# Adaptive-norm sparse attention and convolution, key-retrieved experts, then two gated attention layers

A Trainium2 kernel in raw Bass, and a series of changes to it. Each change is traced through the code, then its result is given.

The kernel keeps 256 tokens as `xT` in SBUF and runs a first block of indexed attention, gated convolution and retrieved experts, then `LAYERS` = 2 further layers inside a `Fori` loop on each engine. `sp` streams weights through the four-slot `wring`, the matrix engine multiplies rounded high and low parts into PSUM banks, and `act`, `dve` and `pool` between them evacuate, normalise, mask and split. For the experts, `pool` issues 256 gathers from `peer_uv`, each of one row per partition, into 14 `pair(n)` slots while `dve` forms dot products and `act` forms gates and diagonal weights. Constants and masks are made once, and per-layer data such as `lcol`, `sink` and `wsT` are loaded once; all are read later. All order between engines comes from explicit semaphore waits, with `Chain` counting steps that an engine must wait for on its own results.

## The inputs

The reference program's inputs, by name, type and shape:

~~~text
x: float32 [1, 256, 1024]
c: float32 [1, 1024]
norm1_w: float32 [1024]
norm2_w: float32 [1024]
w_ada: float32 [1024, 6144]
b_ada: float32 [6144]
w_in: float32 [1024, 3656]
q_norm_w: float32 [64]
k_norm_w: float32 [64]
conv_w: float32 [3, 512]
conv_b: float32 [512]
attn_out_norm_w: float32 [512]
conv_out_norm_w: float32 [512]
w_out: float32 [1024, 1024]
peer_wq: float32 [1024, 2048]
peer_subkeys: float32 [8, 2, 128, 128]
peer_u: float32 [16384, 1024]
peer_v: float32 [16384, 1024]
w_in_2: float32 [2, 1024, 4864]
b_in_2: float32 [2, 4864]
attn_sinks_2: float32 [2, 8]
gmlp_ln_g_2: float32 [2, 512]
gmlp_ln_b_2: float32 [2, 512]
w_spatial_2: float32 [2, 4, 128, 128]
b_spatial_2: float32 [2, 4, 128]
w_branch_attn_2: float32 [2, 512, 1024]
w_branch_gmlp_2: float32 [2, 512, 1024]
w_out_2: float32 [2, 1024, 1024]
b_out_2: float32 [2, 1024]
ln_g_2: float32 [2, 1024]
ln_b_2: float32 [2, 1024]
~~~

## The kernel

This version passes the check below. Parts that the changes do not touch are left out, as marked.

~~~python
from collections import namedtuple
from contextlib import ExitStack
import concourse.bass as bass
from concourse import mybir
ALU = mybir.AluOpType
ACT = mybir.ActivationFunctionType
AX = mybir.AxisListType.X
F32 = mybir.dt.float32
F32R = mybir.dt.float32r
I32 = mybir.dt.int32
U32 = mybir.dt.uint32
P = 128
T = 256
NT = T // P
D = 1024
KC = D // P
HEADS, DH = 8, 64
HC = HEADS * DH // P
TOPK = 64
IDX_SCALE = (64 ** -0.5) * (8 ** -0.5)
ATT_SCALE = DH ** -0.5
EXPERT_HEADS, KEYS, PICKS = 8, 128, 16
LAYERS = 2
ALPHA = (2 * LAYERS) ** 0.25
RMS_EPS, LN_EPS = 1e-6, 1e-5
LOW = -3.0e38
MASKED = -1.0e30
RING = 4
PRING = 4
WUNIT = KC * 256
WPIECE = KC * P
ADA_RING = 5
UNIT_0_AFTER = 12
ADA_TILES = 6 * D // P
SLOTS, LOW_SLOTS = 14, 6
PAIRS = SLOTS - LOW_SLOTS
AHEAD = 2
EXPERTS = 4
N1W, N2W, B_ADA, CONV_W, CONV_B, ATT_W, CNV_W, Q_W, K_W, COLS = 0, 8, 16, 64, 76, 80, 84, 88, 89, 90
BQ, BK, BUG, BZG, BZA, BGA, BGG, BOUT, LNG, LNB, LCOLS = 0, 4, 5, 9, 13, 17, 25, 33, 41, 49, 57
RV, RVG, RSP, LROWS = 0, 128, 640, 1152
def halves(name, n=512, chunks=KC, width=256):
    return [(name, at, min(width, n - at), chunks) for at in range(0, n, width)]
# ... lines 44 to 47 left out
MIX_UNITS = len(UNITS_1)
def queries_of(h):
    return ("wq", h * 2 * KEYS, 2 * KEYS, KC)
def keys_of(h):
    return ("sub", h * 2 * KEYS, 4 * KEYS, 1)
# ... lines 53 to 66 left out
ADA_AFTER = {3: range(16, 21), 6: (21, 22), 7: (23, 24), 8: (25, 26), 9: (27, 28), 18: range(29, 40), 22: range(40, 48)}
# ... lines 68 to 73 left out
def ada_column(n):
    return n if n >= 2 * KC else n // 2 + (KC if n % 2 == 0 else 0)
def starts(units):
    at = [0]
    for _, _, width, chunks in units:
        at.append(at[-1] + width * chunks)
    return at
AT_1, AT_2 = starts(UNITS_1), starts(UNITS_2)
GROUP = 4
LAYER_STEPS = 32
# ... lines 84 to 93 left out
LAST_PICK = NT * EXPERT_HEADS * PICKS - 1
LOW_PICKS = LAST_PICK // SLOTS * SLOTS
assert LAST_PICK % SLOTS < PAIRS
GROUPS_BEFORE = [0]
for g in range(NT * EXPERT_HEADS):
    GROUPS_BEFORE.append(GROUPS_BEFORE[-1] + len(groups_of(g)))
def head1(h):
    return 2 * (h % 4) + h // 4
class Chain:
    def __init__(self, eng, sem, spare=None):
        self.eng, self.sem, self.base, self.n, self.spare = eng, sem, 0, 0, spare
    def mark(self, ins):
        self.n += 1
        ins.then_inc(self.sem, 1)
    def wait(self, back=0):
        self.eng.wait_ge(self.sem, self.base + self.n - back)
        if self.spare is not None:
            self.eng.sem_inc(self.spare)
    def link(self, ins):
        self.mark(ins)
        self.wait()
    def enter(self, i, per):
        self.start = self.base + self.n
        self.base, self.n, self.per = i * per + self.start, 0, per
    def leave(self, trips):
        assert self.n == self.per, (self.n, self.per)
        self.base, self.n, self.spare = self.start + trips * self.per, 0, None
def build(nc, a, out):
    ctx = ExitStack()
    with ctx:
        def sb(name, shape, dt=F32):
            return ctx.enter_context(nc.sbuf_tensor(name, shape, dt))
        def sem(name):
            return ctx.enter_context(nc.semaphore(name))
        wring = sb("wring", [P, RING, WUNIT])
        with ExitStack() as rounded_parts:
            whi, wlo = [rounded_parts.enter_context(nc.sbuf_tensor(n, [P, PRING, WPIECE], F32R)) for n in ("whi", "wlo")]
            xh, xl = [rounded_parts.enter_context(nc.sbuf_tensor(n, [P, KC, T], F32R)) for n in ("xh", "xl")]
        low_pairs = sb("low_pairs", [P, LOW_SLOTS, 2 * D])
        rows = sb("rows", [P, PAIRS, 2 * D])
        xT = sb("xT", [P, KC, T])
        hT = sb("hT", [P, KC, T])
        work = sb("work", [P, 8192])
        wsT = sb("wsT", [P, LAYERS * 4, P])
        pq = sb("pq", [P, 2, 2, T])
        sink = sb("sink", [P, LAYERS, HEADS])
        cols = sb("cols", [P, COLS])
        lcol = sb("lcol", [P, LAYERS, LCOLS])
        mod = sb("mod", [P, 48])
        gain = sb("gain", [P, KC])
        eps = sb("eps", [P, 2])
        ident = sb("ident", [P, P])
        ones = sb("ones", [P, P])
        mean = sb("mean", [P, P])
        blk = sb("blk", [P, P])
        rstd = sb("rstd", [P, T])
        smax = sb("smax", [P, NT, HEADS])
        ssum = sb("ssum", [P, NT, HEADS])
        ssink = sb("ssink", [P, NT, HEADS])
        warm = sb("warm", [P, 1])
        ystat = sb("ystat", [P, NT, 2])
        top8 = sb("top8", [P, NT, 8])
        bn = sb("bn", [P, NT, 6])
        mv = sb("mv", [P, NT, 2])
        flat = rows[:, :, :].rearrange("p r d -> p (r d)")
        class Area:
            def __init__(self, ap, at=0):
                self.ap, self.at = ap, at
            def take(self, n):
                self.at += n
                assert self.at <= self.ap.shape[1]
                return self.ap[:, self.at - n:self.at]
        r1 = Area(flat)
        ada = r1.take(ADA_RING * D).rearrange("p (s d) -> p s d", s=ADA_RING)
# ... lines 168 to 185 left out
        yaT = iqT
        relu = p_buf
        w2 = Area(work[:, :])
        w2.take(4096)
        s_all = w2.take(NT * EXPERT_HEADS * 2 * KEYS).rearrange("p (g k) -> p g k", k=2 * KEYS)
        w3 = Area(work[:, :])
        diag = w3.take(PICKS * P).rearrange("p (j q) -> p j q", q=P)
        s_left = w3.take(2 * KEYS).rearrange("p (s k) -> p s k", s=2)
        half_top = w3.take(2 * PICKS).rearrange("p (s k) -> p s k", s=2)
        half_idx = w3.take(2 * PICKS).bitcast(U32).rearrange("p (s k) -> p s k", s=2)
        combo = w3.take(PICKS * PICKS)
        combo_left = w3.take(PICKS * PICKS)
        top = w3.take(PICKS)
        pos = w3.take(PICKS).bitcast(U32)
        place = w3.take(2 * PICKS).bitcast(U32).rearrange("p (s k) -> p s k", s=2)
        hit = w3.take(2 * PICKS * PICKS).rearrange("p (s k n) -> p s k n", s=2, n=PICKS)
        picked = w3.take(2 * PICKS).rearrange("p (s k) -> p s k", s=2)
        expert = [w3.take(PICKS).bitcast(I32) for _ in range(EXPERTS)]
        negtop = w3.take(1)
        gate = [w3.take(PICKS) for _ in range(EXPERTS)]
        gate_sum = [w3.take(1) for _ in range(EXPERTS)]
        gate_inv = [w3.take(1) for _ in range(EXPERTS)]
        dots = [w3.take(PICKS) for _ in range(2)]
        act_dots = [w3.take(PICKS) for _ in range(2)]
        weight = [w3.take(PICKS) for _ in range(2)]
        assert w3.at <= 4096
        count16 = sb("count16", [P, PICKS], I32)
        def pair(n):
            k = n % SLOTS
            return rows[:, k, :] if k < PAIRS else low_pairs[:, k - PAIRS, :]
        r4 = Area(flat)
        qT = r4.take(HC * T).rearrange("p (c t) -> p c t", t=T)
        kT = r4.take(T)
        v2 = r4.take(NT * P).rearrange("p (n f) -> p n f", n=NT)
        vg = r4.take(NT * 512).rearrange("p (n f) -> p n f", n=NT)
        p2 = r4.take(HEADS * (P + T))
        p2_buf = [p2[:, 0:HEADS * P], p2[:, HEADS * P:]]
        pt2 = r4.take(HEADS * (P + T))
        pt2_buf = [pt2[:, 0:HEADS * P], pt2[:, HEADS * P:]]
        za = r4.take(HC * T).rearrange("p (c t) -> p c t", t=T)
        ug = r4.take(HC * T).rearrange("p (c t) -> p c t", t=T)
        zg = r4.take(HC * T).rearrange("p (c t) -> p c t", t=T)
        ytok2 = r4.take(NT * 512).rearrange("p (n f) -> p n f", n=NT)
        sgg = p2[:, 0:KC * T].rearrange("p (c t) -> p c t", t=T)
        brow = r4.take(LAYERS * LROWS)[0:1].rearrange("o (l n) -> o l n", l=LAYERS)
        ya2T = qT
        sga = hT
        w4 = Area(work[:, :])
        xb = w4.take(KC * T).rearrange("p (c t) -> p c t", t=T)
        res = w4.take(KC * T).rearrange("p (c t) -> p c t", t=T)
        bias8 = w4.take(HEADS * T).rearrange("p (h k) -> p h k", k=T)
        sq2 = pt2[:, 0:KC * T].rearrange("p (c t) -> p c t", t=T)
        lnv = w4.take(LAYERS * 2 * 512).rearrange("p (l k f) -> p l k f", l=LAYERS, k=2)
        distance = rstd[:, :].bitcast(I32)
        def full(ap):
            return ap.bitcast(F32)
        pj = ctx.enter_context(nc.psum_tensor("pj", [P, 2, 512], F32))
        aux = ctx.enter_context(nc.psum_tensor("aux", [P, 6, 512], F32))
        peer_sum = [aux[:, 2 + 2 * t:4 + 2 * t, :].rearrange("p b n -> p (b n)") for t in range(NT)]
        h2_tok = [pj[:, :, :].rearrange("p b n -> p (b n)"), aux[:, 0:2, :].rearrange("p b n -> p (b n)")]
        x_loaded, c_loaded, cols_loaded, par_loaded = sem("x_loaded"), sem("c_loaded"), sem("cols_loaded"), sem("par_loaded")
        w_loaded = [sem(f"w_loaded{s}") for s in range(RING)]
        ada_loaded = [sem(f"ada_loaded{s}") for s in range(ADA_RING)]
        ada_used = sem("ada_used")
        pool_chain, dve_chain, act_chain = sem("pool_chain"), sem("dve_chain"), sem("act_chain")
        pool_spare, dve_spare, sp_spare = sem("pool_spare"), sem("dve_spare"), sem("sp_spare")
        const_ready = sem("const_ready")
        c_silu = sem("c_silu")
        squares = sem("squares")
        sums = sem("sums")
        h_weighted, rstd_ready, mod_ready = sem("h_weighted"), sem("rstd_ready"), sem("mod_ready")
        std_ready = sem("std_ready")
        h_ready = sem("h_ready")
        h_scaled = sem("h_scaled")
        proj = sem("proj")
        w_hi = {"a": sem("w_hi_act"), "p": sem("w_hi_pool")}
        w_lo = {"d": sem("w_lo_dve"), "p": sem("w_lo_pool")}
        h_split, mix_hi, mix_split = sem("h_split"), sem("mix_hi"), sem("mix_split")
        xh_ready, x_split = sem("xh_ready"), sem("x_split")
        y_hi, y_split, merged_hi, merged_split = sem("y_hi"), sem("y_split"), sem("merged_hi"), sem("merged_split")
        taken_act, taken_dve = sem("taken_act"), sem("taken_dve")
        idx_raw, idx_relu, idx_score, idx_causal, keep_ready = (
            sem("idx_raw"), sem("idx_relu"), sem("idx_score"), sem("idx_causal"), sem("keep_ready"))
        qk_sq, qk_sum, qk_std, qk_ready = sem("qk_sq"), sem("qk_sum"), sem("qk_std"), sem("qk_ready")
        u_ready, conv_y, conv_sq, conv_sum, conv_std, conv_done = (
            sem("u_ready"), sem("conv_y"), sem("conv_sq"), sem("conv_sum"), sem("conv_std"), sem("conv_done"))
        def at(l, per, k):
            return k if l is None else l * per + k
        names = ("logits", "negmax", "probs", "p_turned", "p_out", "summed", "y_ready",
                 "y_sq", "y_std", "y_turned", "y_done", "sink_in", "sink_exp")
        att1 = {s: sem(f"att1_{s}") for s in names}
        att2 = {s: sem(f"att2_{s}") for s in names}
        queries, queries_out = sem("queries"), sem("queries_out")
        expert_scores, scores_out = sem("expert_scores"), sem("scores_out")
        late_loaded = sem("late_loaded")
        h2_turned = sem("h2_turned")
        routed, gate_exp, dotted, dots_act, weighted, diag_ready = (
            sem("routed"), sem("gate_exp"), sem("dotted"), sem("dots_act"), sem("weighted"), sem("diag_ready"))
        pair_loaded = [sem(f"pair_loaded{s}") for s in range(SLOTS)]
        pair_used = sem("pair_used")
        x_ready = sem("x_ready")
        bias_iota, bias_lin, bias_ready = sem("bias_iota"), sem("bias_lin"), sem("bias_ready")
        vn_ready, vn_std, vn_stat = sem("vn_ready"), sem("vn_std"), sem("vn_stat")
        mixed, yg_ready, gated = sem("mixed"), sem("yg_ready"), sem("gated")
        xb_ready = sem("xb_ready")
        means, centred, centred_sq, variances, ln_std, ln_scaled = (
            sem("means"), sem("centred"), sem("centred_sq"), sem("variances"), sem("ln_std"), sem("ln_scaled"))
        stored = sem("stored")
        BANKS_1 = [2] * 3 + [2, 1, 1] + [2] * 2 + [1] * NT + [2] * 6 + [2] * 4
        BANKS_2 = [2] * 2 + [1] * 2 + [1] * NT + [2] * 6 + [2] * 8 + [2] * 12
        OWN_1 = ["a"] * (4 + 2 + 4 + 4 + NT + 4 + 4 + 4) + ["d"] * 8
        OWN_2 = ["a"] * (4 + 1 + 1 + NT + 4 + 4 + 4 + 8 + 8) + ["d"] * 24
        M1, M2 = len(OWN_1), len(OWN_2)
        assert len(BANKS_1) % 2 == 0 and len(BANKS_2) % 2 == 0
        def seats(banks):
            out, m = [], 0
            for b, n in enumerate(banks):
                out += [(b, j, m, m + n) for j in range(n)]
                m += n
            return out
        SEATS_1, SEATS_2 = seats(BANKS_1), seats(BANKS_2)
        assert len(SEATS_1) == M1 and len(SEATS_2) == M2
        def chunk_out(m, l=None, width=T):
            b, j, _, _ = (SEATS_1 if l is None else SEATS_2)[m]
            return pj[:, b % 2, j * T:j * T + width]
        def chunk_wait(eng, m, l=None):
            if l is None:
                eng.wait_ge(proj, SEATS_1[m][3])
            else:
                eng.wait_ge(proj, l * M2 + (M1 + SEATS_2[m][3]))
        def done(units, token_major):
            n, out = 0, []
            for name, at, width, _ in units:
                for j in range(width // P):
                    if name not in token_major:
                        n += 1
# ... lines 322 to 344 left out
        def w_wait(eng, n, l=None):
            if l is None:
                eng.wait_ge(w_loaded[n % RING], 16 * (n // RING + 1))
            else:
                eng.wait_ge(w_loaded[(N1 + n) % RING], l * (16 * N2 // RING) + 16 * ((N1 + n) // RING + 1))
        def w_slot(n, l=None):
            _, _, width, chunks = (UNITS_1 if l is None else UNITS_2)[n]
            s = n % RING if l is None else (N1 + n) % RING
            return wring[:, s, 0:chunks * width].rearrange("p (k n) -> p k n", n=width)
        def parts(n, l=None):
            piece = (PIECES_1 if l is None else PIECES_2)[n]
            return [z[:, piece.place % PRING, 0:piece.chunks * P].rearrange("p (k n) -> p k n", n=P) for z in (whi, wlo)]
        def part_pairs(n):
            def at_(k, l):
                s = (PIECES_1 if l is None else PIECES_2)[n].place % PRING
                return [z[:, s:s + 2, k * P:(k + 1) * P] for z in (whi, wlo)]
            return at_
        def piece_of_unit(n, l=None):
            piece = (PIECES_1 if l is None else PIECES_2)[n]
            return w_slot(piece.unit, l)[:, :, piece.column:piece.column + P]
# ... lines 365 to 382 left out
        def split_lo(eng, who, n, l=None):
            assert (LO_1 if l is None else LO_2)[n] == who
            if l is None:
                eng.wait_ge(w_hi["a"], n + 1)
            else:
                by = HI_2[n]
                eng.wait_ge(w_hi[by], l * HI_2.count(by) + ((len(LO_1) if by == "a" else 0) + HI_2[:n + 1].count(by)))
            hi, lo = parts(n, l)
            eng.tensor_tensor(lo, piece_of_unit(n, l), full(hi), ALU.subtract).then_inc(w_lo[who], 1)
# ... lines 392 to 397 left out
        def last_piece(u, plan):
            return max(n for n, z in enumerate(plan) if z.unit == u)
        def q1(h, t):
            return qn[64 * (h // 4):64 * (h // 4) + 64, h % 4, t * P:(t + 1) * P]
        def k1(h, s):
            return kn[64 * (h // 4):64 * (h // 4) + 64, h % 4, 0:s]
        def q2(h, t):
            return qT[64 * (h // 4):64 * (h // 4) + 64, h % 4, t * P:(t + 1) * P]
        def k2(h, s):
            return kT[64 * (h // 4):64 * (h // 4) + 64, 0:s]
        def probs(buf, t, h):
            s = (t + 1) * P
            return buf[t][:, h * s:(h + 1) * s]
        def probs_T(buf, t, s):
            return buf[t][:, s * HEADS * P:(s + 1) * HEADS * P].rearrange("p (h q) -> p h q", q=P)
        def logit_bank(t, h):
            return aux[:, h // 4, (h % 4) * P:(h % 4 + 1) * P] if t == 0 else \
                aux[:, 2 + h // 2, (h % 2) * T:(h % 2 + 1) * T]
        block = ctx.enter_context(nc.Block())
        @block.sync
        def _(sp):
            sp.dma_start(xT[:, :, :], a["xT"].rearrange("c p t -> p c t")).then_inc(x_loaded, 16)
            def load_ada(n):
                if n >= ADA_RING:
                    sp.wait_ge(ada_used, n - ADA_RING + 1)
                sp.dma_start(ada[:, n % ADA_RING, :], a["w_ada"][ada_column(n)]).then_inc(ada_loaded[n % ADA_RING], 16)
            def load_unit(n):
                sp.dma_start(wring[:, n % RING, 0:AT_1[n + 1] - AT_1[n]], a["w1"][:, AT_1[n]:AT_1[n + 1]]).then_inc(w_loaded[n % RING], 16)
# ... lines 426 to 446 left out
            with sp.Fori(0, LAYERS) as l:
                for n, (name, at, width, chunks) in enumerate(UNITS_2):
# ... lines 449 to 458 left out
                    else:
                        k = last_piece(n - RING + N2, PIECES_2)
                        who = LO_2[k]
                        sp.wait_ge(w_lo[who], l * LO_2.count(who) + (LO_1.count(who) - LO_2[k + 1:].count(who)))
                    sp.dma_start(wring[:, slot, 0:width * chunks],
                                 a["w2"][bass.ds(l, 1), :, AT_2[n]:AT_2[n + 1]].rearrange("o p n -> (o p) n")).then_inc(w_loaded[slot], 16)
            sp.wait_ge(x_ready, KC * (1 + LAYERS))
            sp.dma_start(out.rearrange("c p t -> p c t"), xT[:, :, :]).then_inc(stored, 16)
            sp.wait_ge(stored, 16)
        @block.gpsimd
        def _(pool):
            chain = Chain(pool, pool_chain)
            spare = pool_spare
            pool.memset(eps[:, 0:1], RMS_EPS).then_inc(const_ready, 1)
            pool.memset(eps[:, 1:2], LN_EPS).then_inc(const_ready, 1)
            pool.memset(ones[:, :], 1.0).then_inc(const_ready, 1)
            pool.memset(mean[:, :], 1.0 / D).then_inc(const_ready, 1)
            chain.link(pool.memset(ident[:, :], 0.0))
            pool.affine_select(out=ident[:, :], in_=ident[:, :], compare_op=ALU.not_equal, fill=1.0, base=0,
                               pattern=[[-1, P]], channel_multiplier=1).then_inc(const_ready, 1)
            chain.link(pool.memset(blk[:, :], 1.0))
            pool.affine_select(out=blk[:, 0:DH], in_=blk[:, 0:DH], compare_op=ALU.is_ge, fill=0.0, base=DH - 1,
                               pattern=[[0, DH]], channel_multiplier=-1).then_inc(const_ready, 1)
            pool.affine_select(out=blk[:, DH:], in_=blk[:, DH:], compare_op=ALU.is_ge, fill=0.0, base=-DH,
                               pattern=[[0, DH]], channel_multiplier=1).then_inc(const_ready, 1)
            pool.iota(count16[:, :], pattern=[[1, PICKS]], base=0, channel_multiplier=0).then_inc(const_ready, 1)
            pool.memset(u[:, :, 0:2], 0.0).then_inc(const_ready, 1)
            pool.wait_ge(rstd_ready, 1)
            for c in range(KC):
                pool.wait_ge(h_weighted, c + 1)
                pool.tensor_tensor(hT[:, c, :], hT[:, c, :], rstd[:, :], ALU.mult).then_inc(h_scaled, 1)
            for n in range(4, 12):
                split_lo(pool, "p", n)
            for t in range(NT):
                pool.wait_ge(idx_score, t + 1)
                pool.affine_select(out=score[t], in_=score[t], compare_op=ALU.is_ge, fill=LOW, base=t * P,
                                   pattern=[[-1, (t + 1) * P]], channel_multiplier=1).then_inc(idx_causal, 1)
                split_lo(pool, "p", 12 + t)
            for n in range(14, LO_1.rindex("p") + 1):
                split_lo(pool, "p", n)
            pool.wait_ge(par_loaded, 48)
            pool.affine_select(out=wsT[:, :, :], in_=wsT[:, :, :], compare_op=ALU.is_ge, fill=0.0, base=0,
                               pattern=[[0, LAYERS * 4], [1, P]], channel_multiplier=-1).then_inc(const_ready, 1)
            base = 4 + 2 + 4 + 4 + NT
            for c in range(HC):
                pool.wait_ge(taken_act, base + 4 + c + 1)
                pool.tensor_tensor(u[:, c, 2:], u[:, c, 2:], cc[:, c, :], ALU.mult).then_inc(u_ready, 1)
            for g in range(NT * EXPERT_HEADS):
                pool.wait_ge(routed, g + 1)
                for j in range(PICKS):
                    n = g * PICKS + j
                    if n >= SLOTS:
                        pool.wait_ge(pair_used, n - SLOTS + 1)
                    pool.indirect_dma_start(
                        out=pair(n), out_offset=None, in_=a["peer_uv"],
                        in_offset=bass.IndirectOffsetOnAxis(ap=expert[g % EXPERTS][:, j:j + 1], axis=0)) \
                        .then_inc(pair_loaded[n % SLOTS], 16)
            pool.iota(distance, pattern=[[-1, T]], base=P, channel_multiplier=1).then_inc(bias_iota, 1)
            pool.wait_ge(bias_lin, HEADS)
            chain.link(pool.affine_select(out=bias8[:, :, :], in_=bias8[:, :, :], compare_op=ALU.is_ge, fill=MASKED,
                                          base=P, pattern=[[0, HEADS], [-1, T]], channel_multiplier=1))
            pool.affine_select(out=bias8[:, :, :], in_=bias8[:, :, :], compare_op=ALU.is_ge, fill=MASKED,
                               base=-1, pattern=[[0, HEADS], [1, T]], channel_multiplier=-1).then_inc(bias_ready, 1)
            pool.wait_ge(pair_used, LOW_PICKS)
            with pool.Fori(0, LAYERS) as l:
                split_hi(pool, 0, l)
                split_lo(pool, "p", 0, l)
                split_hi(pool, 3, l)
                pool.wait_ge(x_ready, l * KC + KC)
                pool.wait_ge(taken_dve, l * D2 + D1)
                pool.sem_inc(spare)
                for c in range(KC):
                    ins = pool.tensor_scalar(xb[:, c, :], xT[:, c, :], ALPHA, None, ALU.mult)
                    ins.then_inc(xb_ready, 1)
                for n in range(14, 22, 2):
                    split_hi(pool, n, l)
                for n in range(38, 58):
                    split_lo(pool, "p", n, l)
        @block.scalar
        def _(act):
            chain = Chain(act, act_chain)
            act.dma_start(cbc, a["c"].partition_broadcast(P).rearrange("p o d -> p (o d)")).then_inc(c_loaded, 16)
            act.dma_start(cols[:, :], a["cols"]).then_inc(cols_loaded, 16)
            act.wait_ge(c_loaded, 16)
            nc.scalar.activation(cbc, cbc, ACT.Silu).then_inc(c_silu, 1)
            act.wait_ge(x_loaded, 16)
            for c in range(KC):
                nc.scalar.activation(sq[:, c, :], xT[:, c, :], ACT.Square).then_inc(squares, 1)
            act.wait_ge(cols_loaded, 16)
            for c in range(KC):
                nc.scalar.activation(hT[:, c, :], xT[:, c, :], ACT.Copy, scale=cols[:, N1W + c:N1W + c + 1]).then_inc(h_weighted, 1)
            act.wait_ge(const_ready, 2)
            act.wait_ge(sums, 1)
            nc.scalar.activation(rstd[:, :], aux[:, 0, 0:T], ACT.Sqrt, bias=eps[:, 0:1], scale=1.0 / D).then_inc(std_ready, 1)
            rounded = [0]
            def round_to(n, l=None):
                for k in range(rounded[0], n):
                    if l is None or HI_2[k] == "a":
                        split_hi(act, k, l)
                rounded[0] = n
            for c in range(KC):
                if 2 * c == UNIT_0_AFTER:
                    round_to(2)
                act.wait_ge(h_scaled, c + 1)
                act.wait_ge(mod_ready, 2 * c + 2)
                for h in (xh, hT):
                    ins = nc.scalar.activation(h[:, c, :], hT[:, c, :], ACT.Identity, bias=mod[:, c:c + 1], scale=gain[:, c:c + 1])
                ins.then_inc(h_ready, 1)
            round_to(PRING)
            act.dma_start(wsT[:, :, :], a["wsT"].rearrange("g s t -> s g t")).then_inc(par_loaded, 16)
            act.dma_start(sink[:, :, :].rearrange("p l h -> p (l h)"),
                          a["sink"].partition_broadcast(P).rearrange("p o d -> p (o d)")).then_inc(par_loaded, 16)
            act.dma_start(lcol[:, :, :], a["lcol"]).then_inc(par_loaded, 16)
            taken = [0]
            def take(dst, func=ACT.Copy, l=None, width=T, sq_to=None, **kw):
                m = taken[0]
                taken[0] += 1
                chunk_wait(act, m, l)
                if sq_to is not None:
                    nc.scalar.activation(sq_to, chunk_out(m, l, width), ACT.Square).then_inc(qk_sq, 1)
                nc.scalar.activation(dst, chunk_out(m, l, width), func, **kw).then_inc(taken_act, 1)
            for c in range(4):
                take(iqT[:, c, :])
                if c % 2:
                    round_to(6 + c // 2)
            take(ikT)
            take(iw[:, :, :].rearrange("p n h -> p (n h)"), width=NT * HEADS)
            round_to(9)
            for b in range(6):
                act.wait_ge(idx_raw, b + 1)
                dst = relu[0][:, b * 512:(b + 1) * 512] if b < 2 else relu[1][:, (b - 2) * 512:(b - 1) * 512]
                nc.scalar.activation(dst, aux[:, b, :], ACT.Relu).then_inc(idx_relu, 1)
            for c in range(4):
                take(qn[:, c, :], sq_to=sq[:, c, :])
                if c % 2:
                    round_to(c + 10)
            for c in range(4):
                take(kn[:, c, :], sq_to=sq[:, 4 + c, :])
                if c % 2:
                    round_to(c + 14)
            def qk_root(n):
                for b in range(2):
                    act.wait_ge(qk_sum, 2 * n + b + 1)
                    nc.scalar.activation(sq[:, 4 * n + 2 * b:4 * n + 2 * b + 2, :].rearrange("p c t -> p (c t)"),
                                         aux[:, 2 * n + b, :], ACT.Sqrt, bias=eps[:, 0:1], scale=1.0 / DH).then_inc(qk_std, 1)
# ... lines 604 to 612 left out
            def exps(s, buf, t, l=None):
                act.wait_ge(s["negmax"], at(l, NT, t + 1))
                for h in range(HEADS):
                    nc.scalar.activation(probs(buf, t, h), probs(buf, t, h), ACT.Exp, bias=smax[:, t, h:h + 1],
                                         accum_out=ssum[:, t, h:h + 1]).then_inc(s["probs"], 1)
# ... lines 618 to 673 left out
            def score_out(h):
                act.wait_ge(expert_scores, h + 1)
                nc.scalar.copy(s_all[:, h::EXPERT_HEADS, :], aux[:, h % 2, :].rearrange("p (n k) -> p n k", n=NT)).then_inc(scores_out, 1)
            def gate_exps(g):
                act.wait_ge(routed, g + 1)
                nc.scalar.activation(gate[g % EXPERTS], top, ACT.Exp, bias=negtop, accum_out=gate_sum[g % EXPERTS]).then_inc(gate_exp, 1)
# ... lines 680 to 683 left out
                    gate_exps(h - 1)
            for g in range(NT * EXPERT_HEADS):
                for k, (first, size) in enumerate(groups_of(g)):
                    some = slice(first, first + size)
                    act.wait_ge(dotted, g * PICKS + first + size)
                    nc.scalar.activation(act_dots[g % 2][:, some], dots[g % 2][:, some], ACT.Gelu_apprx_tanh).then_inc(dots_act, 1)
                    act.wait_ge(weighted, GROUPS_BEFORE[g] + k + 1)
                    for j in range(first, first + size):
                        if g:
                            act.wait_ge(pair_used, (g - 1) * PICKS + j + 1)
                        nc.scalar.activation(diag[:, j, :], ident[:, :], ACT.Copy, scale=weight[g % 2][:, j:j + 1]).then_inc(diag_ready, 1)
                    h = g + AHEAD + 1
                    if h < EXPERT_HEADS and k == 1:
                        score_query(h)
                    if h < EXPERT_HEADS and k == 2:
                        score_out(h)
                if g + AHEAD < NT * EXPERT_HEADS:
                    gate_exps(g + AHEAD)
            act.wait_ge(pair_used, LOW_PICKS)
            act.dma_start(brow.rearrange("o l n -> o (l n)"), a["brow"]).then_inc(late_loaded, 16)
            act.wait_ge(routed, NT * EXPERT_HEADS)
            act.dma_start(lnv.rearrange("p l k f -> p (l k f)"),
                          a["lnv"].partition_broadcast(P).rearrange("p o d -> p (o d)")).then_inc(late_loaded, 16)
            def input_hi(l):
                for c in range(KC):
                    act.wait_ge(x_ready, l * KC + (c + 1))
                    nc.scalar.copy(xh[:, c, :], xT[:, c, :]).then_inc(xh_ready, 1)
            input_hi(0)
            with act.Fori(0, LAYERS) as l:
                taken[0] = 0
                def col(n):
                    return lcol[:, bass.ds(l, 1), n:n + 1].rearrange("p o n -> p (o n)")
                rounded[0] = 0
                round_to(PRING, l)
                for c in range(4):
                    take(qT[:, c, :], ACT.Identity, l, bias=col(BQ + c))
                    if c % 2:
                        round_to(c + 5, l)
                take(kT, ACT.Identity, l, bias=col(BK))
                round_to(9, l)
                take(v2[:, :, :].rearrange("p n f -> p (n f)"), ACT.Copy, l)
                round_to(10, l)
                for t in range(NT):
                    take(vg[:, t, :], ACT.Gelu, l, width=512)
                    round_to(12 + 2 * t, l)
                for c in range(4):
                    take(ug[:, c, :], ACT.Gelu, l, bias=col(BUG + c))
                    if c % 2:
                        round_to(c + 15, l)
                for t in range(NT):
                    exps(att2, p2_buf, t, l)
                for t in range(NT):
                    act.wait_ge(att2["sink_in"], l * NT + (t + 1))
                    nc.scalar.activation(ssink[:, t, :], ssink[:, t, :], ACT.Exp).then_inc(att2["sink_exp"], 1)
                for c in range(4):
# ... lines 739 to 792 left out
        def _(pe):
# ... lines 794 to 802 left out
            def by_parts(o, w, x, start=True, stop=True):
                mm(o, w[0], x[0], start=start, stop=False)
                mm(o, w[0], x[1], start=False, stop=False)
                return mm(o, w[1], x[0], start=False, stop=stop)
            def input_parts(ready, count, at=0):
                seen = set()
                def chunk_parts(k):
                    if k not in seen:
                        pe.wait_ge(ready, count(k))
                        seen.add(k)
                    return xh[:, at + k, :], xl[:, at + k, :]
# ... lines 814 to 853 left out
            def index_weights(step):
                t = step // (KC // NT)
                for k in range(NT * step - t * KC, NT * (step + 1) - t * KC):
                    mm(chunk_out(small)[:, t * HEADS:(t + 1) * HEADS], hT[:, k, t * P:(t + 1) * P], w[:, k, P:P + HEADS],
                       start=(k == 0), stop=(k == KC - 1))
# ... lines 859 to 927 left out
            def turn_h2(t):
                for c in range(KC):
                    ins = nc.tensor.transpose(h2_tok[t][:, c * P:(c + 1) * P], hT[:, c, t * P:(t + 1) * P], ident[:, :])
                ins.then_inc(h2_turned, 1)
# ... lines 932 to 977 left out
            with pe.Fori(0, LAYERS) as l:
                chunk[0], piece[0] = 0, 0
                pe.wait_ge(const_ready, 10)
                def bias_row(n, width):
                    return brow[:, bass.ds(l, 1), n:n + width].rearrange("o l n -> o (l n)")
                x = input_parts(x_split, lambda k: l * KC + (k + 1))
                whole(x, 4, l)
# ... lines 985 to 1006 left out
                for t in range(NT):
                    pe.wait_ge(vn_ready, l * NT + (t + 1))
                    for g in range(4):
                        o = aux[:, 4 + t, g * P:(g + 1) * P]
                        mm(o, vg[:, t, g * P:(g + 1) * P], wsT[:, bass.ds(l * 4 + g, 1), :].rearrange("p o t -> p (o t)"), start=True, stop=False)
                        ins = mm(o, ones[0:1, :], bias_row(RSP + g * P, P), start=False, stop=True)
                    ins.then_inc(mixed, 1)
# ... lines 1014 to 1029 left out
        def _(dve):
# ... lines 1031 to 1039 left out
            def ada_bias(lo, hi):
                dve.wait_ge(ada_used, hi)
                chain.link(v.tensor_tensor(mod[:, lo:hi], mod[:, lo:hi], cols[:, B_ADA + lo:B_ADA + hi], ALU.add))
            def ada_tiles(lo, hi):
                ada_dots(lo, hi)
                ada_bias(lo, hi)
            def part(n):
                return mod[:, n * KC:(n + 1) * KC]
# ... lines 1048 to 1057 left out
            def low_to(n, l=None):
                for k in range(lowered[0], n):
                    split_lo(dve, "d", k, l)
                lowered[0] = n
            def h_low(c):
                dve.wait_ge(h_ready, c + 1)
                v.tensor_tensor(xl[:, c, :], hT[:, c, :], full(xh[:, c, :]), ALU.subtract).then_inc(h_split, 1)
# ... lines 1065 to 1146 left out
            low_to(31)
            base = 4 + 2 + 4 + 4 + NT
            for c in range(HC):
                dve.wait_ge(taken_act, base + 8 + c + 1)
                chain.wait(back=HC - 1 - c)
                v.tensor_tensor(cc[:, c, :], cc[:, c, :], cb[:, c, :], ALU.mult).then_inc(conv_y, 1)
# ... lines 1153 to 1188 left out
            ada_tiles(5 * KC, 6 * KC)
            def flat2(ap):
                return ap.rearrange("p s k -> p (s k)")
            def top16(*lists):
                n = len(lists)
# ... lines 1194 to 1205 left out
            def route_halves(g):
                dve.wait_ge(scores_out, min(g, EXPERT_HEADS - 1) + 1)
                top16(*[(s_all[:, g, s * KEYS:(s + 1) * KEYS], s_left[:, s, :], half_top[:, s, :], half_idx[:, s, :]) for s in range(2)])
# ... lines 1209 to 1227 left out
            def route(g):
                route_halves(g)
                route_pairs(g)
                route_experts(g)
# ... lines 1232 to 1242 left out
            def join(t):
                for c in range(KC):
                    x = xT[:, c, t * P:(t + 1) * P]
                    ins = v.scalar_tensor_tensor(x, peer_sum[t][:, c * P:(c + 1) * P], mod[:, 5 * KC + c:5 * KC + c + 1], x, ALU.mult, ALU.add)
                    if t:
                        ins.then_inc(x_ready, 1)
            for g in range(AHEAD):
                route(g)
            for g in range(NT * EXPERT_HEADS):
                t, nxt = g // EXPERT_HEADS, g + AHEAD
                if g % EXPERT_HEADS == 0:
                    dve.wait_ge(h2_turned, t + 1)
                dve.wait_ge(gate_exp, g + 1)
                chain.link(v.reciprocal(gate_inv[g % EXPERTS], gate_sum[g % EXPERTS]))
                for k, (first, size) in enumerate(groups_of(g)):
                    for j in range(first, first + size):
                        dot(g, j)
                    weigh(g, k, first, size)
                    if nxt < NT * EXPERT_HEADS:
                        if k == 0:
                            route_halves(nxt)
                        if k == 1:
                            route_pairs(nxt)
                        if k == 2:
                            route_experts(nxt)
                    elif g == NT * EXPERT_HEADS - 1 and k == 2:
                        dve.wait_ge(bias_iota, 1)
                        for h in range(HEADS):
                            v.tensor_scalar(bias8[:, h, :], distance, -(2.0 ** -(h + 1)) / ATT_SCALE, None, ALU.mult).then_inc(bias_lin, 1)
                if g == EXPERT_HEADS + 1:
                    dve.wait_ge(pair_used, EXPERT_HEADS * PICKS)
                    join(0)
            dve.wait_ge(pair_used, LAST_PICK + 1)
            join(1)
            with dve.Fori(0, LAYERS) as l:
                chain.enter(l, LAYER_STEPS)
                chain.spare = spare
                def taken(n):
                    dve.wait_ge(taken_act, l * A2 + (A1 + n))
                def col(n):
                    return lcol[:, bass.ds(l, 1), n:n + 1].rearrange("p o n -> p (o n)")
                lowered[0] = 1
                def merged_low(c):
                    dve.wait_ge(merged_hi, l * KC + (c + 1))
                    v.tensor_tensor(xl[:, c, :], sga[:, c, :], full(xh[:, c, :]), ALU.subtract).then_inc(merged_split, 1)
                low_to(1, l)
                for c in range(KC):
                    dve.wait_ge(xh_ready, l * KC + (c + 1))
                    v.tensor_tensor(xl[:, c, :], xT[:, c, :], full(xh[:, c, :]), ALU.subtract).then_inc(x_split, 1)
                low_to(12, l)
                for t in range(NT):
                    taken(6 + t + 1)
                    chain.link(v.bn_stats(bn[:, t, :], vg[:, t, :]))
                    v.bn_aggr(mv[:, t, :], bn[:, t, :]).then_inc(vn_stat, 1)
                low_to(14, l)
                dve.wait_ge(bias_ready, 1)
                for t in range(NT):
                    mask_logits(att2, p2_buf, lambda t, h: bias8[:, h, (NT - 1 - t) * P:], t, l)
                    sk = sink[:, bass.ds(l, 1), :].rearrange("p o h -> p (o h)")
                    chain.link(v.tensor_tensor(smax[:, t, :], smax[:, t, :], sk, ALU.max))
                    v.tensor_scalar(smax[:, t, :], smax[:, t, :], -1.0, None, ALU.mult).then_inc(att2["negmax"], 1)
# ... lines 1304 to 1312 left out
                for t in range(NT):
                    dve.wait_ge(vn_std, l * NT + (t + 1))
                    chain.link(v.reciprocal(mv[:, t, 1:2], mv[:, t, 1:2]))
                    chain.link(v.tensor_scalar(vg[:, t, :], vg[:, t, :], mv[:, t, 0:1], mv[:, t, 1:2], ALU.subtract, ALU.mult))
                    chain.link(v.tensor_tensor(vg[:, t, :], vg[:, t, :], lnv[:, bass.ds(l, 1), 0, :].rearrange("p o f -> p (o f)"), ALU.mult))
                    v.tensor_tensor(vg[:, t, :], vg[:, t, :], lnv[:, bass.ds(l, 1), 1, :].rearrange("p o f -> p (o f)"), ALU.add) \
                        .then_inc(vn_ready, 1)
                taken(8 + 8)
# ... lines 1321 to 1366 left out
def kernel(**inputs):
# ... lines 1368 to 1377 left out
    def col(z):
        return z.reshape(-1, P).T
# ... lines 1380 to 1386 left out
    def cut(z, n, width):
        return z[..., at2[n]:at2[n] + width]
    arrays = {
# ... lines 1390 to 1405 left out
        "sink": x["attn_sinks_2"].reshape(1, -1),
        "lcol": np.stack([np.concatenate([col(z) for z in (b2[l][order], b2[l][512:640], cut(b2[l], "ug", 512), cut(b2[l], "zg", 512),
                                                           cut(b2[l], "za", 512), cut(b2[l], "ga", D), cut(b2[l], "gg", D),
                                                           x["b_out_2"][l], x["ln_g_2"][l], x["ln_b_2"][l])], 1)
# ... lines 1410 to 1413 left out
    for name, z in arrays.items():
        arrays[name] = z = np.ascontiguousarray(z)
        aps[name] = nc.dram_tensor("in_" + name, z.shape, mybir.dt.from_np(z.dtype), kind="ExternalInput").ap()
    out = nc.dram_tensor("out_T", (KC, P, T), F32, kind="ExternalOutput").ap()
# ... lines 1418 to 1421 left out
~~~

## The check

Each version is built for the chip and then run in the instruction-level simulator with its race detector on. The run must end, and the outputs must be finite and agree with the reference within bounds. A version can fail by a data race (a PSUM bank conflict among them), a semaphore race, a deadlock, NaN or inf, wrong values, a read of memory that it has not written, or a refusal by the build. The simulator fills memory that was never written with NaN and refuses most reads of bytes that still belong to an earlier tile.

## Change 1, to the kernel above

~~~diff
--- before.py
+++ after.py
@@ -210,6 +210,7 @@
         weight = [w3.take(PICKS) for _ in range(2)]
         assert w3.at <= 4096
         count16 = sb("count16", [P, PICKS], I32)
+        first_rows = sb("first_rows", [P, 1], I32)
         def pair(n):
             k = n % SLOTS
             return rows[:, k, :] if k < PAIRS else low_pairs[:, k - PAIRS, :]
@@ -291,6 +292,7 @@
         means, centred, centred_sq, variances, ln_std, ln_scaled = (
             sem("means"), sem("centred"), sem("centred_sq"), sem("variances"), sem("ln_std"), sem("ln_scaled"))
         stored = sem("stored")
+        rows_listed, lcol_loaded = sem("rows_listed"), sem("lcol_loaded")
         BANKS_1 = [2] * 3 + [2, 1, 1] + [2] * 2 + [1] * NT + [2] * 6 + [2] * 4
         BANKS_2 = [2] * 2 + [1] * 2 + [1] * NT + [2] * 6 + [2] * 8 + [2] * 12
         OWN_1 = ["a"] * (4 + 2 + 4 + 4 + NT + 4 + 4 + 4) + ["d"] * 8
@@ -483,6 +485,7 @@
                                pattern=[[0, DH]], channel_multiplier=1).then_inc(const_ready, 1)
             pool.iota(count16[:, :], pattern=[[1, PICKS]], base=0, channel_multiplier=0).then_inc(const_ready, 1)
             pool.memset(u[:, :, 0:2], 0.0).then_inc(const_ready, 1)
+            pool.iota(first_rows[:, :], pattern=[[0, 1]], base=0, channel_multiplier=1).then_inc(rows_listed, 1)
             pool.wait_ge(rstd_ready, 1)
             for c in range(KC):
                 pool.wait_ge(h_weighted, c + 1)
@@ -496,13 +499,17 @@
                 split_lo(pool, "p", 12 + t)
             for n in range(14, LO_1.rindex("p") + 1):
                 split_lo(pool, "p", n)
-            pool.wait_ge(par_loaded, 48)
+            pool.wait_ge(par_loaded, 32)
             pool.affine_select(out=wsT[:, :, :], in_=wsT[:, :, :], compare_op=ALU.is_ge, fill=0.0, base=0,
                                pattern=[[0, LAYERS * 4], [1, P]], channel_multiplier=-1).then_inc(const_ready, 1)
             base = 4 + 2 + 4 + 4 + NT
             for c in range(HC):
                 pool.wait_ge(taken_act, base + 4 + c + 1)
                 pool.tensor_tensor(u[:, c, 2:], u[:, c, 2:], cc[:, c, :], ALU.mult).then_inc(u_ready, 1)
+            pool.wait_ge(rows_listed, 1)
+            pool.indirect_dma_start(
+                out=lcol[:, :, :].rearrange("p l n -> p (l n)"), out_offset=None, in_=a["lcol"].rearrange("p l n -> p (l n)"),
+                in_offset=bass.IndirectOffsetOnAxis(ap=first_rows[:, :], axis=0)).then_inc(lcol_loaded, 16)
             for g in range(NT * EXPERT_HEADS):
                 pool.wait_ge(routed, g + 1)
                 for j in range(PICKS):
@@ -513,6 +520,7 @@
                         out=pair(n), out_offset=None, in_=a["peer_uv"],
                         in_offset=bass.IndirectOffsetOnAxis(ap=expert[g % EXPERTS][:, j:j + 1], axis=0)) \
                         .then_inc(pair_loaded[n % SLOTS], 16)
+            pool.wait_ge(lcol_loaded, 16)
             pool.iota(distance, pattern=[[-1, T]], base=P, channel_multiplier=1).then_inc(bias_iota, 1)
             pool.wait_ge(bias_lin, HEADS)
             chain.link(pool.affine_select(out=bias8[:, :, :], in_=bias8[:, :, :], compare_op=ALU.is_ge, fill=MASKED,
@@ -568,7 +576,6 @@
             act.dma_start(wsT[:, :, :], a["wsT"].rearrange("g s t -> s g t")).then_inc(par_loaded, 16)
             act.dma_start(sink[:, :, :].rearrange("p l h -> p (l h)"),
                           a["sink"].partition_broadcast(P).rearrange("p o d -> p (o d)")).then_inc(par_loaded, 16)
-            act.dma_start(lcol[:, :, :], a["lcol"]).then_inc(par_loaded, 16)
             taken = [0]
             def take(dst, func=ACT.Copy, l=None, width=T, sq_to=None, **kw):
                 m = taken[0]
@@ -708,6 +715,7 @@
                 for c in range(KC):
                     act.wait_ge(x_ready, l * KC + (c + 1))
                     nc.scalar.copy(xh[:, c, :], xT[:, c, :]).then_inc(xh_ready, 1)
+            act.wait_ge(lcol_loaded, 16)
             input_hi(0)
             with act.Fori(0, LAYERS) as l:
                 taken[0] = 0
@@ -1272,6 +1280,7 @@
                 if g == EXPERT_HEADS + 1:
                     dve.wait_ge(pair_used, EXPERT_HEADS * PICKS)
                     join(0)
+            dve.wait_ge(lcol_loaded, 16)
             dve.wait_ge(pair_used, LAST_PICK + 1)
             join(1)
             with dve.Fori(0, LAYERS) as l:
~~~

The load of `lcol` moves from a plain transfer on the Activation queue to a row gather by `pool`, indexed by `first_rows` and counted by `lcol_loaded`, and the `par_loaded` threshold becomes 32. Two things are to be checked: whether `first_rows` is fully written before the gather reads it, and whether every read of `lcol` on `act` and `dve` comes after `lcol_loaded` reaches 16.

`pool.iota(first_rows[:, :], pattern=[[0, 1]], base=0, channel_multiplier=1)` writes p into partition p, for 128 partitions, and adds 1 to `rows_listed` on completion. `pool.wait_ge(rows_listed, 1)` stands directly before the gather, so one increment meets one wait and every index is in place. Row p of `a["lcol"]`, 2 x 57 = 114 numbers, lands in partition p of `lcol`. On `par_loaded` the transfers of `wsT` and `sink` remain, 16 each, so 32 needs both in full before `affine_select` reads `wsT`.

Only the gather adds to `lcol_loaded`, and it adds 16. The Trainium skill's page "DMA: Bandwidth & Descriptors" states that only the full 16 means that all data has landed. The reads go through the functions `col` inside the `Fori` bodies. `act` waits for 16 before `input_hi(0)` and its loop, and `dve` waits for 16 before `join(1)` and its loop. The gather is issued ahead of the first `pool.wait_ge(routed, g + 1)`, so it needs nothing that follows either wait. Every read comes after the data.

Verdict: it passes the check.

Result: the version passed the check.

## Change 2, on top of change 1

~~~diff
--- before.py
+++ after.py
@@ -715,7 +715,6 @@
                 for c in range(KC):
                     act.wait_ge(x_ready, l * KC + (c + 1))
                     nc.scalar.copy(xh[:, c, :], xT[:, c, :]).then_inc(xh_ready, 1)
-            act.wait_ge(lcol_loaded, 16)
             input_hi(0)
             with act.Fori(0, LAYERS) as l:
                 taken[0] = 0
@@ -1280,7 +1279,6 @@
                 if g == EXPERT_HEADS + 1:
                     dve.wait_ge(pair_used, EXPERT_HEADS * PICKS)
                     join(0)
-            dve.wait_ge(lcol_loaded, 16)
             dve.wait_ge(pair_used, LAST_PICK + 1)
             join(1)
             with dve.Fori(0, LAYERS) as l:
~~~

The waits for `lcol_loaded` on `act` and on `dve` are removed, and the one on `pool` before the `iota` into `distance` remains. Two things are to be checked: whether `bias_iota` orders every `dve` read of `lcol` after the gather has landed, and whether the `x_ready` waits in `input_hi(0)` order every `act` read of `lcol` after it too.

`pool` passes `pool.wait_ge(lcol_loaded, 16)`, which one gather's full 16 alone can meet, and only then issues the `iota` into `distance` that adds 1 to `bias_iota`. `dve` runs `dve.wait_ge(bias_iota, 1)` in the arm `elif g == NT * EXPERT_HEADS - 1 and k == 2:`, at g = 15, before the eight products that `pool.wait_ge(bias_lin, HEADS)` counts. The reads of `lcol` on `dve` go through `col` inside `with dve.Fori(0, LAYERS) as l:`, which follows that wait on the same queue. They therefore come after the gather has landed.

`input_hi(0)` waits for `x_ready` at 1, 2, up to 8. `join(t)` adds to `x_ready` only under `if t:`, so `join(0)` adds nothing and the first eight increments are those of `join(1)`. `dve` issues `join(1)` after the loop over g, hence behind the `bias_iota` wait. The order is gather landed, `iota`, `bias_iota` at 1, `join(1)`, `x_ready`, `input_hi(0)`, and only then the loop in which `act` calls `col`. Both engines stay ordered.

Verdict: it passes the check.

Result: the version passed the check.

## Change 3, to the kernel above

~~~diff
--- before.py
+++ after.py
@@ -568,7 +568,6 @@
             act.dma_start(wsT[:, :, :], a["wsT"].rearrange("g s t -> s g t")).then_inc(par_loaded, 16)
             act.dma_start(sink[:, :, :].rearrange("p l h -> p (l h)"),
                           a["sink"].partition_broadcast(P).rearrange("p o d -> p (o d)")).then_inc(par_loaded, 16)
-            act.dma_start(lcol[:, :, :], a["lcol"]).then_inc(par_loaded, 16)
             taken = [0]
             def take(dst, func=ACT.Copy, l=None, width=T, sq_to=None, **kw):
                 m = taken[0]
~~~

The transfer of `a["lcol"]` into `lcol` on the Activation queue, which added 16 to `par_loaded`, is removed and nothing else is altered. Two things are to be checked: whether `lcol` is written by some instruction before the functions named `col` hand it to `act` and `dve`, and whether `par_loaded` can reach the 48 that `pool` waits for.

`lcol` is allocated by `sb("lcol", [P, LAYERS, LCOLS])`, and the removed line was the transfer that filled it. The functions `col` still slice it as bias operands, for example `bias=col(BQ + c)` in the `Fori` body on `act`. That memory stays unwritten, which is a fault, but those reads stand inside loops that begin after the whole expert phase. The wait on `pool` stands far ahead of them.

Two transfers now add to `par_loaded`, `wsT` and `sink`, 16 each, so it ends at 32. `pool.wait_ge(par_loaded, 48)` lacks 16 that nothing in flight will supply, and `pool` stops there. Behind that wait lie the `wsT` select, so `const_ready` stays at 9 of the 10 asked by `pe.wait_ge(const_ready, 10)`; the four products that raise `u_ready`, which stays at 0; all 256 row gathers; and the `iota` that raises `bias_iota`. `dve.wait_ge(bias_iota, 1)` cannot pass, `join(1)` never runs, and `sp` can never see `x_ready` at 24. The engines halt for good.

Verdict: it deadlocks.

Result: the version deadlocked.

~~~text
DeadlockException: Deadlock detected!
simulate(): machine quiescent with 66 timeline(s) still parked — deadlock:
  core 0 I-152: parked on SemWait { wait: SyncWait { sync_type: semaphore, id: 113, ant_name: Some("ada_used"), wait_mode: sem_ge_imm, wait_value: Some(30), wait_reg: None }, receive_overhead_ns: 0 }
  core 0 I-2021: parked on SemWait { wait: SyncWait { sync_type: semaphore, id: 156, ant_name: Some("conv_y"), wait_mode: sem_ge_imm, wait_value: Some(1), wait_reg: None }, receive_overhead_ns: 8 }
  core 0 I-2023: parked on DeviceAcquire { device: Engine { engine: Activation, component: WAIT_STAGE }, role: OTHER, parts: DeviceParts { mask: 65535, mode: 0 } }
  core 0 I-2025: parked on DeviceAcquire { device: Engine { engine: Activation, component: WAIT_STAGE }, role: OTHER, parts: DeviceParts { mask: 65535, mode: 0 } }
[cut]
~~~
